# A change to a kernel

A Trainium2 kernel in Tile. Each change is traced through the code before it is run; then its result is given, and at the end why.

## The inputs

From the reference program:

~~~python
D_MODEL = 1024
BATCH = 1
SEQ = 256
DEPTH = 2
DEC_BATCH = 1
DEC_SEQ = 32
PAST_LEN = 512
CHUNK = 64
QBLK = 128
D_MIX = D_MODEL
A_WIDTH = D_MIX // 2
A_HEAD_DIM = 64
A_HEADS = A_WIDTH // (2 * A_HEAD_DIM)
A_VDIM = 2 * A_HEAD_DIM
ATTN_SCALE = A_HEAD_DIM ** -0.5
B_WIDTH = D_MIX // 4
POOL_WINDOWS = (2, 4, 8, 16)
N_POOL_GROUPS = len(POOL_WINDOWS)
POOL_GROUP = B_WIDTH // N_POOL_GROUPS
POOL_HIST = max(POOL_WINDOWS) - 1
C_WIDTH = D_MIX // 4
CONV_W = 3
D_FF = 2816
ROPE_THETA = 10000.0
EPS = 1e-6
NEG_INF = -1e30
D_IN = 3 * A_WIDTH + B_WIDTH + 3 * C_WIDTH
SPLITS = [A_WIDTH, 2 * A_WIDTH, 3 * A_WIDTH, 3 * A_WIDTH + B_WIDTH,
          3 * A_WIDTH + B_WIDTH + C_WIDTH, 3 * A_WIDTH + B_WIDTH + 2 * C_WIDTH]
kernel_name = 'hybrid_stream_diffattn_pool_conv_step'
F32 = jnp.float32
_drawn_inputs = setup_inputs
def setup_inputs(seed: int = 0) -> dict:
    key = jax.random.key(seed)
    ks = jax.random.split(key, 32)
    def nrm(k, shape, s):
        return jax.random.normal(k, shape, F32) * s
    def gain(k, shape):
        return 1.0 + 0.1 * jax.random.normal(k, shape, F32)
    return {
        'x_prompt': nrm(ks[0], (BATCH, SEQ, D_MODEL), 1.0),
        'x_sample': nrm(ks[1], (DEC_BATCH, DEC_SEQ, D_MODEL), 1.0),
        'cache_k': nrm(ks[2], (DEPTH, DEC_BATCH, PAST_LEN, A_HEADS, 2 * A_HEAD_DIM), 1.0),
        'cache_v': nrm(ks[3], (DEPTH, DEC_BATCH, PAST_LEN, A_HEADS, A_VDIM), 1.0),
        'state_pool': nrm(ks[4], (DEPTH, DEC_BATCH, POOL_HIST, B_WIDTH), 1.0),
        'state_conv': nrm(ks[5], (DEPTH, DEC_BATCH, CONV_W - 1, C_WIDTH), 1.0),
        'norm_ffn1': gain(ks[6], (DEPTH, D_MODEL)),
        'ffn1_gate': nrm(ks[7], (DEPTH, D_MODEL, D_FF), D_MODEL ** -0.5),
        'ffn1_up': nrm(ks[8], (DEPTH, D_MODEL, D_FF), D_MODEL ** -0.5),
        'ffn1_down': nrm(ks[9], (DEPTH, D_FF, D_MODEL), D_FF ** -0.5),
        'norm_mix': gain(ks[10], (DEPTH, D_MODEL)),
        'w_in': nrm(ks[11], (DEPTH, D_MODEL, D_IN), D_MODEL ** -0.5),
        'lambda_q1': nrm(ks[12], (DEPTH, A_HEAD_DIM), 0.1),
        'lambda_k1': nrm(ks[13], (DEPTH, A_HEAD_DIM), 0.1),
        'lambda_q2': nrm(ks[14], (DEPTH, A_HEAD_DIM), 0.1),
        'lambda_k2': nrm(ks[15], (DEPTH, A_HEAD_DIM), 0.1),
        'subln': gain(ks[16], (DEPTH, A_VDIM)),
        'pool_w': nrm(ks[17], (DEPTH, N_POOL_GROUPS, POOL_GROUP, POOL_GROUP), POOL_GROUP ** -0.5),
        'pool_scale': gain(ks[18], (DEPTH, B_WIDTH)),
        'conv_w': nrm(ks[19], (DEPTH, CONV_W, C_WIDTH), CONV_W ** -0.5),
        'w_out': nrm(ks[20], (DEPTH, D_MIX, D_MODEL), D_MIX ** -0.5),
        'norm_ffn2': gain(ks[21], (DEPTH, D_MODEL)),
        'ffn2_gate': nrm(ks[22], (DEPTH, D_MODEL, D_FF), D_MODEL ** -0.5),
        'ffn2_up': nrm(ks[23], (DEPTH, D_MODEL, D_FF), D_MODEL ** -0.5),
        'ffn2_down': nrm(ks[24], (DEPTH, D_FF, D_MODEL), D_FF ** -0.5),
        'final_norm': gain(ks[25], (D_MODEL,)),
    }
def setup_inputs(seed=0):
    import zlib
    import numpy as np
    out = dict(_drawn_inputs(seed))
    spreads = {}
    factors = {}
    for name, (base, spread) in spreads.items():
        noise = np.random.default_rng([zlib.crc32(name.encode()), seed]).standard_normal(out[name].shape)
        drawn = base * np.exp(spread * noise) if base else spread * noise
        out[name] = __import__('jax').numpy.asarray(drawn.astype(out[name].dtype))
    for name, factor in factors.items():
        out[name] = (out[name] * factor).astype(out[name].dtype)
    return out
~~~

## The kernel

This version passes the check below. Parts that the changes do not touch are left out, as marked.

~~~python
import math
from contextlib import ExitStack
import numpy as np
import concourse.bass as bass
import concourse.tile as tile
from concourse import mybir
from concourse.masks import make_identity
F32 = mybir.dt.float32
F32R = mybir.dt.float32r
I32 = mybir.dt.int32
AF = mybir.ActivationFunctionType
ALU = mybir.AluOpType
AX = mybir.AxisListType
ET = mybir.EngineType
PSUM = bass.MemoryType.PSUM
P = 128
D = 1024
KD = D // P
SEQ = 256
DEC = 32
T = SEQ + DEC
PAST = 512
DEPTH = 2
DFF = 2816
KF = DFF // P
H = 4
HD = 64
HIST = 15
EPS = 1e-6
NEG = -1e30
# ... lines 31 to 43 stand in the diff
C_PSC = C_SUB + DEPTH
C_CW = C_PSC + 2 * DEPTH
C_SP = C_CW + 6 * DEPTH
C_SC = C_SP + 2 * DEPTH * HIST
NPAR = C_SC + 2 * DEPTH * 2
# ... lines 49 to 57 left out
def tile_step(ctx, tc, xT, head, w_gu, w_dn, w_in, w_out, rest, ck, cvp,
              yT, kT_o, vT_o, pool_o, conv_o):
    nc = tc.nc
    V, S, G, PE = nc.vector, nc.scalar, nc.gpsimd, nc.tensor
    const = ctx.enter_context(tc.tile_pool(name="const", bufs=1))
    xp = ctx.enter_context(tc.tile_pool(name="xp", bufs=1))
# ... lines 64 to 72 stand in the diff
        chunks += [w_dn[l, 0, j] for j in range(KF // 2)]
        chunks += [w_in[l, j] for j in range(10)]
        chunks += [w_out[l, j] for j in range(4)]
        chunks += [w_gu[l, 1, j] for j in range(KF)]
        chunks += [w_dn[l, 1, j] for j in range(KF // 2)]
    raw, whl = {}, {}
    pos = [0, 0]
    def load_to(n):
        while pos[0] <= min(n, len(chunks) - 1):
            t = raws.tile([P, RAW], F32, tag="raw", name="raw")[:, 0:CH]
# ... lines 83 to 86 left out
    def split_to(n):
        while pos[1] <= min(n, len(chunks) - 1):
            i = pos[1]
            r = raw.pop(i)
            r3 = r.rearrange("p (a b) -> p a b", b=P)
            pieces = []
            for a in range(2):
                wh = wsp.tile([P, 8, P], F32R, tag="wh", name="wh")
                wl = wsp.tile([P, 8, P], F32R, tag="wl", name="wl")
                src = r3[:, 8 * a:8 * a + 8, :]
                S.activation(wh, src, AF.Copy)
                V.tensor_tensor(wl, src, wh.bitcast(F32), ALU.subtract)
                pieces.append((wh, wl))
# ... lines 100 to 102 left out
    def next_chunk():
# ... lines 104 to 107 left out
        return whl.pop(i)
# ... lines 109 to 114 left out
    def load_head(n):
        t = raws.tile([P, RAW], F32, tag="raw", name="raw")
# ... lines 117 to 121 left out
        if n == 0:
            G.tensor_copy(gains, t[:, 0:KD])
            g01.append(t[:, 0:2])
        for a in range(2):
            o = KD + a * HK
            hx.append(t[:, o:o + T])
            hw.append(t[:, o + T:o + HK].rearrange("p (a b) -> p a b", b=P))
# ... lines 129 to 137 left out
    pw_t = rest_t[:, R_PW:].rearrange("p (a d) -> p a d", d=P)
    def load_params(after):
        S.activation(rest_t[:, 0:1], after, AF.Copy)
        nc.sync.dma_start(rest_t, rest)
# ... lines 142 to 148 stand in the diff
    ident = const.tile([P, P], F32, tag="ident", name="ident")
    make_identity(nc, ident)
    mhalf = const.tile([P, 3], F32, tag="mhalf", name="mhalf")
    G.memset(mhalf, -0.5)
# ... lines 153 to 155 left out
    def operands(k, g):
# ... lines 157 to 161 left out
        else:
            S.activation(xh[k], x, AF.Copy, scale=gc)
        V.scalar_tensor_tensor(xl[k], x, gc, xh[k].bitcast(F32), ALU.mult, ALU.subtract)
    def square(k, x=None):
        sq = tmp.tile([P, T], F32, tag=("ssum" if k == 0 else "sq"), name="sq")
        S.activation(sq, xs[k] if x is None else x, AF.Square)
        if k == 0:
            ssum[0] = sq
        else:
# ... lines 171 to 177 stand in the diff
        V.tensor_scalar(a, ps[:, 0:3], 1.0 / D, EPS, ALU.mult, ALU.add)
        return diag(a)
    def diag(a):
        r = tmp.tile([P, 3], F32, tag="rs_r", name="rs_r")
        G.tensor_tensor(r, a, mhalf, ALU.pow)
        dg = tmp.tile([P, T], F32, tag="rs_d", name="rs_d", bufs=1)
        for b, (_, o, n) in enumerate(TB):
# ... lines 185 to 197 stand in the diff
        sh = tmp.tile([P, T], I32, tag="rs_u", name="rs_u", bufs=1)
        V.tensor_scalar(sh, a.bitcast(I32), 1, None, ALU.logical_shift_right)
        y = tmp.tile([P, T], I32, tag="rs_y", name="rs_y", bufs=1)
        V.tensor_scalar(y, sh, -1.0, float(0x5f3759df), ALU.mult, ALU.add)
# ... lines 202 to 209 left out
    def mm3(acc, w, b, mh, ml, first, last):
        wh, wl = w[b // 8]
        b = b % 8
        PE.matmul(acc, wh[:, b, :], mh, start=first, stop=False)
# ... lines 214 to 220 stand in the diff
    def lambda_sums():
        lp = tmp.tile([P, T], F32, tag="t1", name="lam_p")[:, 0:DEPTH * 2 * HD].rearrange("p (a d) -> p a d", d=HD)
        la = lam_in.rearrange("o (a b) d -> o a b d", b=2)
        V.tensor_tensor(lp, la[:, :, 0, :], la[:, :, 1, :], ALU.mult)
# ... lines 225 to 235 left out
    def first_tiles(hp):
        a6 = [acc_tile()[:, :T] for _ in range(4)]
        sc = ps_s.tile([P, 2, 512], F32, tag="sc", name="sc")
        a6 += [sc[:, 0, :T], sc[:, 1, :T]]
        pieces = []
        def split(k, a, b):
            if a == 0:
                pieces.append(tuple(wsp.tile([P, 8, P], F32R, tag=t, name=t) for t in ("wh", "wl")))
# ... lines 244 to 247 left out
        def part(k, j, t):
            wh, wl = pieces[k]
            w, x = ((wh, xh), (wh, xl), (wl, xh))[t]
            for q in range(2):
                PE.matmul(a6[2 * j + q], w[:, 2 * j + q, :], x[k], start=k == 0 and t == 0,
                          stop=k == KD - 1 and t == 2)
        with tc.manual_schedule(engines={ET.Activation, ET.DVE, ET.SP}):
# ... lines 255 to 281 left out
            for j in range(HEAD):
# ... lines 283 to 288 left out
                early.append((j, out))
        return early
    def ffn(g_next, first, last):
        with tc.tile_pool(name="hp", bufs=1) as hp:
# ... lines 293 to 295 left out
            def evac(j, a2):
                ag, au = a2
# ... lines 298 to 309 left out
            for j in range(HEAD if first else 0, KF):
# ... lines 311 to 315 left out
                if j == 2:
                    sc = ps_s.tile([P, 2, 512], F32, tag="sc", name="sc")
                    a2 = [sc[:, 0, :], sc[:, 1, :]]
                else:
                    a2 = [acc_tile() for _ in range(2)]
                for k in range(KD):
                    for q in range(2):
                        mm3(a2[q][:, :T], w, 2 * k + q, xh[k], xl[k], k == 0, k == KD - 1)
# ... lines 324 to 332 left out
                if j < 2:
                    early.append((j, a2))
# ... lines 335 to 338 left out
                evac(j, a2)
            w = None
            for m in range(KD):
                acc = acc_tile()
# ... lines 343 to 356 left out
                if last:
                    S.activation(close.yg[:, m, :], xs[m], AF.Copy, scale=par_t[:, 6 * KD + m:6 * KD + m + 1])
                if last and m == 0:
                    S.activation(act0, xs[0][:, 0:1], AF.Sqrt, scale=0.0)
    def mixer(l, g_next):
        with tc.tile_pool(name="mp", bufs=1) as mp, tc.tile_pool(name="mt", bufs=2) as mt, \
# ... lines 363 to 375 left out
            sms = mp.tile([P, 4], F32, tag="sms", name="sms")
            hcR = {}
            yc = {}
            R = [None]
# ... lines 380 to 392 stand in the diff
            def start(g):
                t = [clock[0] + LAG, None, g]
                tasks.append(t)
                advance(t, t[0])
                return t
            def advance(t, at):
                stage[0] = stage[1] = at
                need = next(t[2], None)
                if need is None:
# ... lines 402 to 424 stand in the diff
                while True:
                    todo = min(((ready_at(t), n) for n, t in enumerate(tasks)), default=(never, 0))
                    if todo[0] > clock[0]:
                        return
                    issue(tasks[todo[1]], todo[0])
            def finish_task(t):
                while t in tasks:
                    at = ready_at(t)
                    others = [(ready_at(o), n) for n, o in enumerate(tasks) if o is not t and not o[1][1]]
                    first = min(others, default=(never, 0))
                    if first[0] < at:
                        issue(tasks[first[1]], first[0])
                    else:
                        issue(t, at)
            def finish_tasks():
                while tasks:
                    at, n = min((ready_at(t), n) for n, t in enumerate(tasks))
                    assert at < never
                    issue(tasks[n], at)
            def finish_until(keys):
                while any(k not in done for k in keys):
# ... lines 446 to 451 stand in the diff
            class Costed:
                def __init__(self, eng, name):
                    self.eng, self.name = eng, name
                def __getattr__(self, op):
                    f = getattr(self.eng, op)
                    def call(out, *a, **kw):
# ... lines 458 to 467 stand in the diff
                            c = 0.15
                        charge(self.name, c)
                        return f(out, *a, **kw)
                    return call
# ... lines 472 to 478 stand in the diff
                r3 = raw.pop(i).rearrange("p (a b) -> p a b", b=P)
                whl[i] = []
                pos[1] = i + 1
                for a in range(2):
                    wh = wsp.tile([P, 8, P], F32R, tag="wh", name="wh")
                    wl = wsp.tile([P, 8, P], F32R, tag="wl", name="wl")
                    whl[i].append((wh, wl))
                    for b in range(0, 8, SPLIT):
                        src, sl = r3[:, 8 * a + b:8 * a + b + SPLIT, :], slice(b, b + SPLIT)
                        yield wait()
                        S.activation(wh[:, sl, :], src, AF.Copy)
                        yield wait()
                        V.tensor_tensor(wl[:, sl, :], src, wh[:, sl, :].bitcast(F32), ALU.subtract)
            def chunk():
                i = cur[0]
# ... lines 494 to 509 stand in the diff
                dg = tmp.tile([P, T], F32, tag="rs_d", name="rs_d", bufs=1)
# ... lines 511 to 523 stand in the diff
                    b = a ^ 1
                    S.activation(zw[32 * a:32 * a + 32, :], acc[32 * b:32 * b + 32, :T], AF.Copy)
# ... lines 526 to 531 stand in the diff
                    V.tensor_tensor(kT[h], z[:, :SEQ], zw[:, :SEQ], ALU.add)
                    V.tensor_tensor(kts[:, h, PAST:], z[:, SEQ:], zw[:, SEQ:], ALU.add)
                    nc.sync.dma_start(kT_o[l, h, :, 0:SEQ], kT[h])
                    nc.sync.dma_start(kT_o[l, h, :, SEQ:T], kts[:, h, PAST:])
                    mark(("k", h))
                else:
                    V.tensor_tensor(qT[h], z, zw, ALU.add)
                    mark(("q", h))
            def val(acc, h):
# ... lines 541 to 565 stand in the diff
                yield wait("sc", 1.3, ("k", h))
                sc = ps_s.tile([P, 2, 512], F32, tag="sc", name="sc")
                for c in range(2):
                    r = slice(64 * c, 64 * c + 64)
                    PE.matmul(sc[:, c, 0:256], qT[h][r, 128:256], kT[h][r, 0:256], start=True, stop=True)
                    PE.matmul(sc[:, c, 256:384], qT[h][r, 0:128], kT[h][r, 0:128], start=True, stop=True)
                yield wait()
                for c in range(2):
                    V.memset(sc[0:64, c, 64:448].rearrange("p (a b) -> p a b", b=128)[:, 1:3, 0:64], NEG)
                nm = mt.tile([P, 4], F32, tag="nm", name="nm")
                V.tensor_reduce(nm[:, 0:2], sc[:, :, 256:384], AX.X, ALU.max)
                V.tensor_reduce(nm[:, 2:4], sc[:, :, 0:256], AX.X, ALU.max)
                V.tensor_scalar(nm, nm, -0.125, None, ALU.mult)
                yield wait()
                e = mt.tile([P, 2, 384], F32, tag="e", name="e")
                sm = mt.tile([P, 4], F32, tag="sm", name="sm")
                for c in range(2):
                    S.activation(e[:, c, 256:384], sc[:, c, 256:384], AF.Exp, scale=0.125,
                                 bias=nm[:, c:c + 1], accum_out=sm[:, 2 * c:2 * c + 1])
                    S.activation(e[:, c, 0:256], sc[:, c, 0:256], AF.Exp, scale=0.125,
                                 bias=nm[:, 2 + c:3 + c], accum_out=sm[:, 2 * c + 1:2 * c + 2])
                release("sc")
                yield wait()
                fr = mt.tile([P, 2], F32, tag="fr", name="fr")
                V.reciprocal(fr, sm[:, 2:4])
                V.scalar_tensor_tensor(fr, fr, nlam[:, l:l + 1], sm[:, 0:2], ALU.mult, ALU.mult)
                a = e[:, 0, :]
                V.scalar_tensor_tensor(a[:, 256:384], e[:, 1, 256:384], fr[:, 0:1], e[:, 0, 256:384],
                                       ALU.mult, ALU.add)
# ... lines 595 to 610 stand in the diff
                PE.matmul(o[:, P:2 * P], aT[:, 128:256], vtk[:, 1, es], start=False, stop=True)
                yield from finish(o, sm[:, 0:2], 2, lambda t: t[:, h, 0:SEQ], ("m", h))
            def finish(o, s1, n, dst, key):
                yield wait()
                on = mt.tile([P, 2, P], F32, tag="on", name="on")
                ssq = mt.tile([P, 2], F32, tag="ssq", name="ssq")
                for b in range(n):
                    S.activation(on[:, b, :], o[:, b * P:(b + 1) * P], AF.Square, accum_out=ssq[:, b:b + 1])
                t = mt.tile([P, 2], F32, tag="nf", name="nf")
                V.scalar_tensor_tensor(t[:, :n], s1, EPS, s1, ALU.mult, ALU.mult)
                yield wait()
                V.scalar_tensor_tensor(t[:, :n], ssq[:, :n], 1.0 / P, t[:, :n], ALU.mult, ALU.add)
                yield wait()
                f = mt.tile([P, 2], F32, tag="nf2", name="nf2")
                G.tensor_tensor(f[:, :n], t[:, :n], mhalf[:, :n], ALU.pow)
# ... lines 626 to 634 stand in the diff
                src = tp[:, 0:n * P]
                dh, dl = dst(mh), dst(ml)
                if len(dh.shape) == 3:
                    src = src.rearrange("p (h t) -> p h t", h=H)
# ... lines 639 to 653 stand in the diff
                        for c in range(2):
                            r = slice(64 * c, 64 * c + 64)
                            PE.matmul(dst[c][32 * h:32 * h + 32, 0:n], qT[h][r, SEQ:T], kts[r, h, k0:k0 + n],
                                      start=True, stop=True)
                yield wait()
# ... lines 659 to 665 stand in the diff
                V.tensor_tensor(nm[:, 0:2], nm[:, 0:2], nm[:, 2:4], ALU.max)
                V.tensor_scalar(nm[:, 0:2], nm[:, 0:2], -0.125, None, ALU.mult)
                yield wait()
                for c in range(2):
                    S.activation(es_t[:, c, 0:PAST], sc[:, c, :], AF.Exp, scale=0.125, bias=nm[:, c:c + 1],
                                 accum_out=sms[:, c:c + 1])
                release("sc")
                for c in range(2):
                    S.activation(es_t[:, c, PAST:], sn[:, c, :], AF.Exp, scale=0.125, bias=nm[:, c:c + 1],
                                 accum_out=sms[:, 2 + c:3 + c])
                yield wait()
                V.tensor_tensor(sms[:, 0:2], sms[:, 0:2], sms[:, 2:4], ALU.add)
                fr = mt.tile([P, 1], F32, tag="frs", name="frs")
                V.reciprocal(fr, sms[:, 1:2])
                V.scalar_tensor_tensor(fr, fr, nlam[:, l:l + 1], sms[:, 0:1], ALU.mult, ALU.mult)
                a = es_t[:, 0, :]
# ... lines 682 to 700 stand in the diff
                        vv = cvt[:, b, h * P:(h + 1) * P] if b < 4 else vsm[:, h * P:(h + 1) * P]
                        PE.matmul(o[32 * h:32 * h + 32, 0:P], aT[kk, b, 32 * h:32 * h + 32], vv,
                                  start=b == 0, stop=b == 4)
                yield from finish(o, sms[:, 0:1], 1, lambda t: t[:, 0:H, SEQ:T], "ms")
            def pool(acc, g):
                L = HIST + SEQ + HIST + DEC
                e = mt.tile([P, L], F32, tag="ext", name="ext")
                G.memset(e[:, 0:HIST], 0.0)
                c0 = C_SP + (l * 2 + g) * HIST
# ... lines 710 to 720 stand in the diff
                    lag = 2
                else:
                    G.tensor_tensor(w2[:, 3:], w[:, 3:], w[:, 1:L - 2], ALU.add)
                    G.tensor_tensor(w[:, 7:], w2[:, 7:], w2[:, 3:L - 4], ALU.add)
                    yield wait()
                    lag = 8
                V.scalar_tensor_tensor(w2[:, HIST:], w[:, HIST - lag:L - lag], con_t[:, K_UP:K_UP + 1],
                                       w[:, HIST:], ALU.mult, ALU.add)
                V.tensor_tensor(w2[:, HIST:HIST + 16], w2[:, HIST:HIST + 16],
                                con_t[:, K_COR + 16 * g:K_COR + 16 * g + 16], ALU.mult)
                d = mt.tile([P, T], F32, tag="pd", name="pd")
                iw = con_t[:, K_INVW + g:K_INVW + g + 1]
                V.scalar_tensor_tensor(d[:, :SEQ], w2[:, HIST:HIST + SEQ], iw, e[:, HIST:HIST + SEQ],
                                       ALU.mult, ALU.subtract)
# ... lines 735 to 741 stand in the diff
                S.activation(mh[:, 4 + g, :], yp[:, :T], AF.Copy, scale=sc)
# ... lines 743 to 753 stand in the diff
                e = mt.tile([P, L], F32, tag="ext", name="cext")
                G.memset(e[:, 0:2], 0.0)
                c0 = C_SC + (l * 2 + g) * 2
                G.tensor_copy(e[:, 2 + SEQ:4 + SEQ], par_t[:, c0:c0 + 2])
                b = times_R(acc, "cgR")
                V.tensor_tensor(e[:, 2:2 + SEQ], b[:, :SEQ], hcR[g][:, :SEQ], ALU.mult)
                V.tensor_tensor(e[:, 4 + SEQ:], b[:, SEQ:], hcR[g][:, SEQ:], ALU.mult)
# ... lines 761 to 767 stand in the diff
                V.scalar_tensor_tensor(y[:, 2:], e[:, 1:L - 1], cw[1], y[:, 2:], ALU.mult, ALU.add)
                V.scalar_tensor_tensor(y[:, 2:], e[:, 2:], cw[2], y[:, 2:], ALU.mult, ALU.add)
                yc[g] = y
                mark(("y", g))
            def gate(acc, g):
# ... lines 773 to 775 left out
                m = mt.tile([P, T], F32, tag="pd", name="cm")
# ... lines 777 to 783 left out
            def after(mi, acc):
# ... lines 785 to 791 left out
                    start(val(acc, mi - 8))
                    if mi == 11:
                        start(val_s())
# ... lines 795 to 800 stand in the diff
                else:
# ... lines 802 to 807 stand in the diff
                xl[m] = xp.tile([P, T], F32R, tag=f"xl{m}", name=f"xl{m}")
                S.activation(xh[m], xs[m], AF.Copy, scale=gc)
                sq = tmp.tile([P, T], F32, tag=("ssum" if m == 0 else "sq"), name="sq")
# ... lines 811 to 814 left out
                    ssum[0] = sq
                else:
                    V.tensor_tensor(ssum[0], ssum[0], sq, ALU.add)
# ... lines 818 to 824 stand in the diff
                    if q == 1 and k == 2:
                        st = start(stats())
            for q in range(2):
                k = KD - 1
                main(a2[q][:, :T], w, q * KD + k, xh[k], xl[k], False, True)
            finish_task(st)
            for q in range(2):
                after(IN_ORDER[q], a2[q])
            if l == 0:
                lambdas()
            for i in range(2, 20, 2):
                w = chunk()
                if i == 4:
                    nc.sync.dma_start(kts[:, :, 0:PAST], ck[l])
# ... lines 839 to 850 stand in the diff
                    w = chunk()
                finish_until([("m", k) for k in ks] + (["ms"] if 0 in ks else []))
                for q in range(4):
                    for a, k in enumerate(ks):
                        main(acc4[q][:, :T], w, (n % 2) * 8 + 2 * q + a, mh[:, k, :], ml[:, k, :],
                             k == order[0], k == order[-1])
                    if n == 3:
                        start(residual(q, acc4[q]))
            S.activation(act0, mh[:, 7, 0:1].bitcast(F32), AF.Silu, scale=0.0)
# ... lines 860 to 870 stand in the diff
            self.yt = [yp.tile([P, D], F32, tag=f"yt{b}", name=f"yt{b}") for b in range(3)]
        def sums(self, c, sq):
# ... lines 873 to 879 stand in the diff
        def finish(self, acc):
            with tc.manual_schedule(engines={ET.Activation, ET.DVE, ET.SP}):
                self.finish_all(acc)
        def finish_all(self, acc):
            m = KD - 1
            sq = tmp.tile([P, T], F32, tag="sq", name="sq")
            for lo, hi in ((0, P), (P, 2 * P), (2 * P, T)):
                V.scalar_tensor_tensor(xs[m][:, lo:hi], acc[:, lo:hi], 0.5, xs[m][:, lo:hi], ALU.mult, ALU.add)
# ... lines 888 to 894 stand in the diff
                for m in ms:
                    o = m % 4 * P
                    PE.transpose(half[b][m // 4][:, o:o + P], self.yg[:, m, t0:t0 + P], ident)
# ... lines 898 to 902 left out
            s, r, t = (yp.tile([P, 3], F32, tag=f"rl_{n}", name=f"rl_{n}") for n in "srt")
            V.scalar_tensor_tensor(self.a, self.ps[:, 3:6], 0.25 / D, self.a, ALU.mult, ALU.add)
# ... lines 905 to 909 left out
            def out(b, lo, hi):
# ... lines 911 to 913 left out
                S.activation(dst[:, 0, :], half[b][0][p, lo:hi], AF.Copy, scale=r[p, b:b + 1])
                V.tensor_scalar(dst[:, 1, :], half[b][1][p, lo:hi], r[p, b:b + 1], None, ALU.mult)
# ... lines 916 to 922 left out
    for l in range(DEPTH):
        ffn(3 * l + 1, l == 0, False)
        mixer(l, 3 * l + 2)
        if l + 1 == DEPTH:
            yp = ctx.enter_context(tc.tile_pool(name="yp", bufs=1))
# ... lines 928 to 936 left out
def _consts():
    half = HD // 2
    inv = np.power(np.float32(10000.0), -np.arange(half, dtype=np.float32) / np.float32(half)).astype(np.float32)
# ... lines 940 to 955 left out
def _pack(i):
# ... lines 957 to 960 left out
    def gu(g, u):
        w = np.stack([g, u], axis=1).reshape(DEPTH, 2, KD, P, KF, P)
        return w.transpose(0, 4, 3, 2, 1, 5).reshape(DEPTH, KF, P, CH)
    def dn(w):
        w = w.reshape(DEPTH, KF, P, KD, P).transpose(0, 2, 3, 1, 4)
        return w.reshape(DEPTH, P, KF // 2, CH).transpose(0, 2, 1, 3)
# ... lines 967 to 973 left out
    w = i['w_in'].reshape(DEPTH, KD, P, 20, P).transpose(0, 3, 2, 1, 4)[:, IN_ORDER]
    w_in = w.reshape(DEPTH, 10, 2, P, KD, P).transpose(0, 1, 3, 2, 4, 5).reshape(DEPTH, 10, P, CH)
    w = i['w_out'].reshape(DEPTH, KD, P, KD, P).transpose(0, 3, 2, 1, 4)
    w1 = w[:, :4][:, :, :, OUT_ORDER].reshape(DEPTH, 4, P, 2, 2, 2, P)
    w1 = w1.transpose(0, 3, 2, 4, 1, 5, 6).reshape(DEPTH, 2, P, CH)
    w2 = w[:, 4:].reshape(DEPTH, 2, 2, P, KD, P).transpose(0, 1, 3, 2, 4, 5).reshape(DEPTH, 2, P, CH)
    w_out = np.concatenate([w1, w2], axis=1)
    cols = []
    for l in range(DEPTH):
        for n in ('norm_ffn1', 'norm_mix', 'norm_ffn2'):
            cols.append(i[n][l].reshape(KD, P).T)
    cols.append(i['final_norm'].reshape(KD, P).T)
    cols.append(i['subln'].T)
    cols.append(i['pool_scale'].reshape(DEPTH * 2, P).T)
    cols.append(i['conv_w'].reshape(DEPTH * 6, P).T)
    cols.append(i['state_pool'][:, 0].reshape(DEPTH, HIST, 2, P).transpose(3, 0, 2, 1).reshape(P, -1))
    cols.append(i['state_conv'][:, 0].reshape(DEPTH, 2, 2, P).transpose(3, 0, 2, 1).reshape(P, -1))
# ... lines 991 to 1004 left out
def kernel(**inputs):
    import concourse.bacc as _bacc
    from concourse.bass_utils import run_bass_kernel_spmd as _run
    nc = _bacc.Bacc("TRN2", target_bir_lowering=False, num_devices=1)
    arrays, args = {}, []
    for name, a in _pack(inputs).items():
        a = np.ascontiguousarray(a)
        arrays[f"in_{name}"] = a
        args.append(nc.dram_tensor(f"in_{name}", a.shape, mybir.dt.from_np(a.dtype), kind="ExternalInput").ap())
    for n, (shape, dt) in enumerate(_OUTS):
        args.append(nc.dram_tensor(f"out_{n}", shape, dt, kind="ExternalOutput").ap())
    with tile.TileContext(nc) as tc, ExitStack() as ctx, tc.manual_schedule(engines={mybir.EngineType.PE}):
        tile_step(ctx, tc, *args)
# ... lines 1018 to 1026 left out
~~~

## The check

Each version is built for the chip and then run in the instruction-level simulator with its race detector on. The run must end, and the outputs must be finite and agree with the reference within bounds. A version can fail by a data race, a semaphore race, a deadlock, NaN or inf, wrong values, a read of memory that it has not written, or a refusal by the build. The simulator fills memory that was never written with NaN and refuses most reads of bytes that still belong to an earlier tile. Tile gives a tile its slot at its first write; tiles of one tag take their slots in the order in which the code first writes them, while other ready work may be reordered; a deadlock over slots is found when the kernel is built.

## Change 1, to the kernel above

~~~diff
--- before.py
+++ after.py
@@ -31,13 +31,14 @@
 CH = 2048
 WARM = 7
 HEAD = 3
+LOGX = []
 LATE = 5
 UNIT = 2 * P
 HK = T + HEAD * UNIT
 RAW = KD + 2 * HK
 SPLIT = 4
 WINDOWS = (2, 4, 8, 16)
-IN_ORDER = [0, 4, 8, 1, 5, 9, 2, 6, 10, 3, 7, 11, 14, 15, 12, 18, 13, 19, 16, 17]
+IN_ORDER = [12, 13, 0, 4, 8, 1, 5, 9, 2, 6, 10, 3, 7, 11, 14, 18, 15, 19, 16, 17]
 OUT_ORDER = [4, 5, 0, 1, 2, 3, 6, 7]
 NG = 7 * KD
 C_SUB = NG
@@ -64,9 +65,15 @@
     raws = ctx.enter_context(tc.tile_pool(name="raws", bufs=3))
     wsp = ctx.enter_context(tc.tile_pool(name="wsp", bufs=5))
     tmp = ctx.enter_context(tc.tile_pool(name="tmp", bufs=2))
-    ps_a = ctx.enter_context(tc.tile_pool(name="ps_a", bufs=4, space=PSUM))
+    ps_b = ctx.enter_context(tc.tile_pool(name="ps_b", bufs=1, space=PSUM))
     ps_s = ctx.enter_context(tc.tile_pool(name="ps_s", bufs=1, space=PSUM))
-    ps_t = ctx.enter_context(tc.tile_pool(name="ps_t", bufs=2, space=PSUM))
+    turn_of = {"acc": [0, 1, 2, 3], "tp": [4, 5]}
+    def bank(i, name):
+        return ps_b.tile([P, 512], F32, tag=f"b{i}", name=name)
+    def next_bank(kind, name):
+        ids = turn_of[kind]
+        ids.append(ids.pop(0))
+        return bank(ids[-1], name)
     chunks = []
     for l in range(DEPTH):
         chunks += [w_gu[l, 0, j] for j in range(KF)]
@@ -142,7 +149,7 @@
         S.activation(xall[:, 0, 0:1], after, AF.Copy)
         nc.sync.dma_start(xall, xT)
     def warm_up(n):
-        warm = ps_a.tile([P, 512], F32, tag="acc", name="warm")
+        warm = next_bank("acc", "warm")
         for _ in range(n):
             PE.matmul(warm[:, 0:P], ones, ones, start=True, stop=True)
     warm_up(WARM)
@@ -171,7 +178,7 @@
             V.tensor_tensor(ssum[0], ssum[0], sq, ALU.add)
     TB = ((0, 0, P), (P, 0, P), (T - P, SEQ - T + P, DEC))
     def stats_a():
-        ps = ps_t.tile([P, 512], F32, tag="tp", name="ps_ss")
+        ps = next_bank("tp", "ps_ss")
         for b, (t0, _, _) in enumerate(TB):
             PE.matmul(ps[:, b:b + 1], ssum[0][:, t0:t0 + P], ones[:, 0:1], start=True, stop=True)
         a = tmp.tile([P, 3], F32, tag="rs_a", name="rs_a")
@@ -185,13 +192,13 @@
             V.tensor_scalar(dg[:, b * P:b * P + n], ident[:, o:o + n], r[:, b:b + 1], None, ALU.mult)
         return dg
     def stats_b(dg):
-        ps = ps_t.tile([P, 512], F32, tag="tp", name="ps_r")
+        ps = next_bank("tp", "ps_r")
         PE.matmul(ps[:, :T], ones, dg, start=True, stop=True)
         R = tmp.tile([P, T], F32, tag="R", name="R")
         V.tensor_copy(R, ps[:, :T])
         return R
     def stats_wide():
-        ps = ps_t.tile([P, 512], F32, tag="tp", name="ps_w")
+        ps = next_bank("tp", "ps_w")
         PE.matmul(ps[:, :T], ones, ssum[0], start=True, stop=True)
         a = tmp.tile([P, T], F32, tag="rs_d", name="rs_w", bufs=1)
         V.tensor_scalar(a, ps[:, :T], 1.0 / D, EPS, ALU.mult, ALU.add)
@@ -214,7 +221,7 @@
         PE.matmul(acc, wl[:, b, :], mh, start=False, stop=False)
         PE.matmul(acc, wh[:, b, :], ml, start=False, stop=last)
     def acc_tile():
-        return ps_a.tile([P, 512], F32, tag="acc", name="acc")
+        return next_bank("acc", "acc")
     nlam = const.tile([P, DEPTH], F32, tag="nlam", name="nlam")
     gsub = const.tile([P, DEPTH], F32, tag="gsub", name="gsub")
     lam_s = const.tile([P, DEPTH * 2], F32, tag="lam_s", name="lam_s")
@@ -380,13 +387,19 @@
             done = {}
             tasks = []
             clock = [0.0]
-            free = {"sc": [0.0], "tp": [0.0, 0.0]}
+            free = {"sc": [0.0], "tp": [0.0] * 6}
+            held = {}
+            got = [0]
+            spare = [1]
             never = 1e9
             busy = {"act": 0.0, "dve": 0.0, "pool": 0.0}
             stage = [0.0, 0.0]
             LAG = 0.2
             MARGIN = 1.1
             def charge(eng, cost):
+                import sys as _s
+                _l=_s._getframe(2).f_code.co_name
+                LOGX.append((l, eng, max(busy[eng], stage[0]), cost, _l, clock[0]))
                 t = max(busy[eng], stage[0]) + cost
                 busy[eng] = t
                 stage[1] = max(stage[1], t)
@@ -402,23 +415,42 @@
                     tasks.remove(t)
                 else:
                     t[0], t[1] = stage[1] + LAG + need[0], need
+            def opening(res):
+                return sorted(free[res])[spare[0] if res == "tp" else 0]
             def ready_at(t):
                 _, res, _, dep = t[1]
                 at = t[0]
                 if dep is not None:
                     at = max(at, done.get(dep, never) + LAG)
-                return max(at + MARGIN, min(free[res])) if res else at
+                return max(at + MARGIN, opening(res)) if res else at
             def issue(t, at):
                 _, res, cost, _ = t[1]
                 if res:
+                    LOGX.append((l,'PE',at,cost,t[2].__name__+' clk%.1f'%clock[0],0))
                     slots = free[res]
-                    slots[slots.index(min(slots))] = never
+                    got[0] = slots.index(min(slots))
+                    slots[got[0]] = never
                     clock[0] = max(clock[0], at) + cost
                     at = clock[0]
                 advance(t, at)
-            def release(res):
-                slots = free[res]
-                slots[slots.index(never)] = stage[1] + LAG
+            def taken(name):
+                b = bank(got[0], name)
+                held[id(b)] = (got[0], b)
+                return b
+            def take(name):
+                while min(free["tp"]) >= never:
+                    at, n = min((ready_at(t), n) for n, t in enumerate(tasks))
+                    assert at < never
+                    issue(tasks[n], at)
+                clock[0] = max(clock[0], min(free["tp"]))
+                got[0] = free["tp"].index(min(free["tp"]))
+                free["tp"][got[0]] = never
+                return taken(name)
+            def release(b):
+                if b == "sc":
+                    free["sc"][0] = stage[1] + LAG
+                else:
+                    free["tp"][held.pop(id(b))[0]] = stage[1] + LAG
             def mark(key):
                 done[key] = stage[1]
             def poll():
@@ -446,6 +478,7 @@
                     at, n = min((ready_at(t), n) for n, t in enumerate(tasks))
                     assert at < never
                     issue(tasks[n], at)
+                LOGX.append((l,'UN',clock[0],max([0]+[done[k] for k in keys]),str(keys)+str([round(done[k],1) for k in keys]),0))
                 clock[0] = max([clock[0]] + [done[k] for k in keys])
             def wait(res=None, cost=0.0, dep=None):
                 return (0.0, res, cost, dep)
@@ -458,10 +491,9 @@
                         n = max(a[0].free_size() if a and hasattr(a[0], "free_size") else 0, out.free_size())
                         if self.name == "act":
                             src = a[0]
-                            c = (0.05 if src.space == PSUM else 0.1) + n / 1200.0 + (0.1 if "accum_out" in kw else 0.0)
-                            c += sum(0.05 for x in ("scale", "bias") if hasattr(kw.get(x), "free_size"))
+                            c = 0.17 + n / 1200.0 + (0.1 if "accum_out" in kw else 0.0)
                         elif self.name == "dve":
-                            c = 0.07 + n / 960.0
+                            c = max(0.18, 0.07 + n / 960.0)
                         elif op == "tensor_tensor":
                             c = 0.3 + 0.165 * n if n < 4 else 0.1 + n * 0.0023
                         else:
@@ -472,7 +504,7 @@
             V, S, G = Costed(nc.vector, "dve"), Costed(nc.scalar, "act"), Costed(nc.gpsimd, "pool")
             def main(*a):
                 mm3(*a)
-                clock[0] += 0.369
+                clock[0] += 0.4
                 poll()
             splits = {}
             def split_task(i):
@@ -494,16 +526,20 @@
                 cur[0] += 1
                 load_to(i + 3)
                 if i in splits:
-                    finish_task(splits.pop(i))
+                    _t=splits.pop(i)
+                    if _t in tasks:
+                        finish_task(_t)
+                    LOGX.append((l,'CH',clock[0],stage[1],i,0))
                 w = whl.pop(i)
                 splits[i + 1] = start(split_task(i + 1))
                 return w
             def stats():
-                ps = ps_t.tile([P, 512], F32, tag="tp", name="ps_ss")
+                ps = take("ps_ss")
                 for b, (t0, _, _) in enumerate(TB):
                     PE.matmul(ps[:, b:b + 1], ssum[0][:, t0:t0 + P], ones[:, 0:1], start=True, stop=True)
                 a = tmp.tile([P, 3], F32, tag="rs_a", name="rs_a")
                 V.tensor_scalar(a, ps[:, 0:3], 1.0 / D, EPS, ALU.mult, ALU.add)
+                release(ps)
                 r = tmp.tile([P, 3], F32, tag="rs_r", name="rs_r")
                 G.tensor_tensor(r, a, mhalf, ALU.pow)
                 yield wait()
@@ -511,13 +547,14 @@
                 for b, (_, o, n) in enumerate(TB):
                     V.tensor_scalar(dg[:, b * P:b * P + n], ident[:, o:o + n], r[:, b:b + 1], None, ALU.mult)
                 yield wait()
-                ps = ps_t.tile([P, 512], F32, tag="tp", name="ps_r")
+                ps = take("ps_r")
                 PE.matmul(ps[:, :T], ones, dg, start=True, stop=True)
                 V.tensor_tensor(sinR, con_t[:, K_SIN:K_SIN + T], ps[:, :T], ALU.mult)
                 V.tensor_tensor(cosR, con_t[:, K_COS:K_COS + T], ps[:, :T], ALU.mult)
                 yield wait()
                 R[0] = tmp.tile([P, T], F32, tag="R", name="R")
                 S.activation(R[0], ps[:, :T], AF.Copy)
+                release(ps)
             def rope(acc, h, isk):
                 zw = mt.tile([P, T], F32, tag="zw", name="zw")
                 for a in range(4):
@@ -526,6 +563,7 @@
                 yield wait()
                 z = mt.tile([P, T], F32, tag="z", name="z")
                 V.tensor_tensor(z, acc[:, :T], cosR, ALU.mult)
+                release(acc)
                 G.tensor_tensor(zw, zw, sinR, ALU.mult)
                 yield wait()
                 if isk:
@@ -541,25 +579,26 @@
                 v = mt.tile([P, SEQ], F32, tag="vT", name="vT")
                 V.tensor_tensor(v, acc[:, :SEQ], R[0][:, :SEQ], ALU.mult)
                 V.tensor_tensor(vcat[:, h, :], acc[:, SEQ:T], R[0][:, SEQ:T], ALU.mult)
+                release(acc)
                 nc.sync.dma_start(vT_o[l, h, :, 0:SEQ], v)
                 nc.sync.dma_start(vT_o[l, h, :, SEQ:T], vcat[:, h, :])
                 yield wait("tp", 0.45)
-                tp = ps_t.tile([P, 512], F32, tag="tp", name="tpv")
+                tp = taken("tpv")
                 for b in range(2):
                     PE.transpose(tp[:, b * P:(b + 1) * P], v[:, b * P:(b + 1) * P], ident)
                 yield wait()
                 S.activation(vtk[:, :, h * P:(h + 1) * P],
                              tp[:, 0:SEQ].rearrange("p (b e) -> p b e", b=2), AF.Copy)
-                release("tp")
+                release(tp)
                 mark(("v", h))
             def val_s():
                 yield wait("tp", 0.22)
-                tp = ps_t.tile([P, 512], F32, tag="tp", name="tpvs")
+                tp = taken("tpvs")
                 PE.transpose(tp[:, 0:P], vcat.rearrange("p h t -> p (h t)"), ident)
                 yield wait()
                 for h in range(H):
                     S.activation(vsm[:, h * P:(h + 1) * P], tp[32 * h:32 * h + 32, 0:P], AF.Copy)
-                release("tp")
+                release(tp)
                 mark("vs")
             def attn_p(h):
                 yield wait(dep=("q", h))
@@ -595,16 +634,16 @@
                 V.scalar_tensor_tensor(a[:, 0:256], e[:, 1, 0:256], fr[:, 1:2], e[:, 0, 0:256],
                                        ALU.mult, ALU.add)
                 yield wait("tp", 0.65)
-                tp = ps_t.tile([P, 512], F32, tag="tp", name="tpa")
+                tp = taken("tpa")
                 for b in range(3):
                     PE.transpose(tp[:, b * P:(b + 1) * P], a[:, b * P:(b + 1) * P], ident)
                 yield wait()
                 aT = mt.tile([P, 384], F32, tag="aT", name="aT")
                 S.activation(aT, tp[:, 0:384], AF.Copy)
-                release("tp")
+                release(tp)
                 yield wait(dep=("v", h))
                 yield wait("tp", 0.65)
-                o = ps_t.tile([P, 512], F32, tag="tp", name="o")
+                o = taken("o")
                 es = slice(h * P, (h + 1) * P)
                 PE.matmul(o[:, 0:P], aT[:, 256:384], vtk[:, 0, es], start=True, stop=True)
                 PE.matmul(o[:, P:2 * P], aT[:, 0:128], vtk[:, 0, es], start=True, stop=False)
@@ -626,9 +665,9 @@
                 yield wait()
                 for b in range(n):
                     S.activation(on[:, b, :], o[:, b * P:(b + 1) * P], AF.Copy, scale=f[:, b:b + 1])
-                release("tp")
+                release(o)
                 yield wait("tp", 0.22 * n)
-                tp = ps_t.tile([P, 512], F32, tag="tp", name="tpo")
+                tp = taken("tpo")
                 for b in range(n):
                     PE.transpose(tp[:, b * P:(b + 1) * P], on[:, b, :], ident)
                 yield wait()
@@ -639,15 +678,16 @@
                 S.activation(dh, src, AF.Copy, scale=gsub[:, l:l + 1])
                 yield wait()
                 V.scalar_tensor_tensor(dl, src, gsub[:, l:l + 1], dh.bitcast(F32), ALU.mult, ALU.subtract)
-                release("tp")
+                release(tp)
                 mark(key)
             def attn_s():
                 yield wait(dep=("q", 3))
                 yield wait(dep=("k", 3))
                 yield wait("sc")
                 yield wait("tp")
+                tn = [taken("scn")]
                 yield wait("tp", 1.3)
-                tn = [ps_t.tile([P, 512], F32, tag="tp", name="scn") for _ in range(2)]
+                tn.append(taken("scn"))
                 sc = ps_s.tile([P, 2, 512], F32, tag="sc", name="scs")
                 for dst, k0, n in ((tn, PAST, DEC), ([sc[:, 0, :], sc[:, 1, :]], 0, PAST)):
                     for h in range(H):
@@ -659,7 +699,7 @@
                 sn = mt.tile([P, 2, DEC], F32, tag="sn", name="sn", bufs=1)
                 for c in range(2):
                     S.activation(sn[:, c, :], tn[c][:, 0:DEC], AF.Copy)
-                    release("tp")
+                    release(tn[c])
                 nm = mt.tile([P, 4], F32, tag="nms", name="nms")
                 V.tensor_reduce(nm[:, 0:2], sc, AX.X, ALU.max)
                 V.tensor_reduce(nm[:, 2:4], sn, AX.X, ALU.max)
@@ -682,19 +722,19 @@
                 V.scalar_tensor_tensor(a, es_t[:, 1, :], fr, es_t[:, 0, :], ALU.mult, ALU.add)
                 aT = mp.tile([P, 5, P], F32, tag="aTs", name="aTs")
                 yield wait("tp", 0.87)
-                tp = ps_t.tile([P, 512], F32, tag="tp", name="tps")
+                tp = taken("tps")
                 for b in range(4):
                     PE.transpose(tp[:, b * P:(b + 1) * P], a[:, b * P:(b + 1) * P], ident)
                 yield wait("tp", 0.22)
-                tp2 = ps_t.tile([P, 512], F32, tag="tp", name="tps2")
+                tp2 = taken("tps2")
                 PE.transpose(tp2[:DEC, 0:P], a[:, PAST:], ident)
                 S.activation(aT[:, 0:4, :], tp.rearrange("p (b q) -> p b q", b=4), AF.Copy)
                 S.activation(aT[:DEC, 4, :], tp2[:DEC, 0:P], AF.Copy)
-                release("tp")
-                release("tp")
+                release(tp)
+                release(tp2)
                 yield wait(dep="vs")
                 yield wait("tp", 1.5)
-                o = ps_t.tile([P, 512], F32, tag="tp", name="os")
+                o = taken("os")
                 for b in range(5):
                     for h in range(H):
                         kk = slice(0, P) if b < 4 else slice(0, DEC)
@@ -710,11 +750,12 @@
                 G.tensor_copy(e[:, HIST + SEQ:2 * HIST + SEQ], par_t[:, c0:c0 + HIST])
                 V.tensor_tensor(e[:, HIST:HIST + SEQ], acc[:, :SEQ], R[0][:, :SEQ], ALU.mult)
                 V.tensor_tensor(e[:, 2 * HIST + SEQ:], acc[:, SEQ:T], R[0][:, SEQ:], ALU.mult)
+                release(acc)
                 nc.sync.dma_start(pool_o[l, g, 0], e[:, SEQ:SEQ + HIST])
                 nc.sync.dma_start(pool_o[l, g, 1], e[:, L - HIST:L])
                 yield wait()
-                w = mt.tile([P, L], F32, tag="ws", name="ws")
-                w2 = mt.tile([P, L], F32, tag="ws2", name="ws2")
+                w = mt.tile([P, L], F32, tag="ws", name="ws", bufs=1)
+                w2 = mt.tile([P, L], F32, tag="ws2", name="ws2", bufs=1)
                 G.tensor_tensor(w[:, 1:], e[:, 1:], e[:, :L - 1], ALU.add)
                 if g == 0:
                     yield wait()
@@ -735,7 +776,7 @@
                 V.scalar_tensor_tensor(d[:, SEQ:], w2[:, 2 * HIST + SEQ:], iw, e[:, 2 * HIST + SEQ:],
                                        ALU.mult, ALU.subtract)
                 yield wait("tp", 0.48)
-                yp = ps_t.tile([P, 512], F32, tag="tp", name="yp")
+                yp = taken("yp")
                 PE.matmul(yp[:, :T], pw_t[:, l * 2 + g, :], d, start=True, stop=True)
                 yield wait()
                 sc = par_t[:, C_PSC + l * 2 + g:C_PSC + l * 2 + g + 1]
@@ -743,11 +784,12 @@
                 yield wait()
                 V.scalar_tensor_tensor(ml[:, 4 + g, :], yp[:, :T], sc, mh[:, 4 + g, :].bitcast(F32),
                                        ALU.mult, ALU.subtract)
-                release("tp")
+                release(yp)
                 mark(("m", 4 + g))
             def times_R(acc, tag):
                 t = mt.tile([P, T], F32, tag=tag, name=tag, bufs=1)
                 V.tensor_tensor(t, acc[:, :T], R[0], ALU.mult)
+                release(acc)
                 return t
             def conv(acc, g):
                 L = 2 + SEQ + 2 + DEC
@@ -761,7 +803,7 @@
                 nc.sync.dma_start(conv_o[l, g, 0], e[:, SEQ:SEQ + 2])
                 nc.sync.dma_start(conv_o[l, g, 1], e[:, L - 2:L])
                 yield wait()
-                y = mt.tile([P, L], F32, tag="ws", name="cy")
+                y = mt.tile([P, L], F32, tag=f"cy{g}", name="cy", bufs=1)
                 cw = [par_t[:, C_CW + l * 6 + j * 2 + g:C_CW + l * 6 + j * 2 + g + 1] for j in range(3)]
                 S.activation(y[:, 2:], e[:, 0:L - 2], AF.Copy, scale=cw[0])
                 yield wait()
@@ -795,6 +837,7 @@
                 elif mi < 14:
                     start(pool(acc, mi - 12))
                 elif mi < 16:
+                    stage[0] = stage[1] = clock[0] + LAG
                     hcR[mi - 14] = times_R(acc, f"hcR{mi - 14}")
                 elif mi < 18:
                     start(gate(acc, mi - 16))
@@ -802,6 +845,7 @@
                     start(conv(acc, mi - 18))
             def residual(m, acc):
                 V.tensor_tensor(xs[m], acc[:, :T], xs[m], ALU.add)
+                release(acc)
                 yield wait()
                 gc = par_t[:, g_next * KD + m:g_next * KD + m + 1]
                 xh[m] = xp.tile([P, T], F32R, tag=f"xh{m}", name=f"xh{m}")
@@ -818,7 +862,7 @@
             nc.scalar.activation(act0, xl[0][:, 0:1].bitcast(F32), AF.Exp, scale=0.0)
             busy["act"] = 1.3
             w = chunk()
-            a2 = [acc_tile() for _ in range(2)]
+            a2 = [take("acc") for _ in range(2)]
             for q in range(2):
                 for k in range(KD - 1):
                     main(a2[q][:, :T], w, q * KD + k, xh[k], xl[k], k == 0, False)
@@ -839,12 +883,13 @@
                 if i == 8:
                     nc.sync.dma_start(cvt, cvp[l])
                 for q in range(2):
-                    acc = acc_tile()
+                    acc = take("acc")
                     for k in range(KD):
                         main(acc[:, :T], w, q * KD + k, xh[k], xl[k], k == 0, k == KD - 1)
                     after(IN_ORDER[i + q], acc)
             order = OUT_ORDER
-            acc4 = [acc_tile() for _ in range(4)]
+            acc4 = [take("acc") for _ in range(4)]
+            spare[0] = 0
             for n in range(4):
                 ks = order[2 * n:2 * n + 2]
                 if n % 2 == 0:
@@ -860,11 +905,13 @@
             for m in range(4, KD):
                 if m % 2 == 0:
                     w = chunk()
-                acc = acc_tile()
+                acc = take("acc")
                 for k in range(KD):
                     main(acc[:, :T], w, (m % 2) * KD + k, mh[:, k, :], ml[:, k, :], k == 0, k == KD - 1)
                 start(residual(m, acc))
             finish_tasks()
+            ids = sorted(range(6), key=lambda i: free["tp"][i])
+            turn_of["acc"], turn_of["tp"] = ids[:4], ids[4:]
     class Close:
         def __init__(self):
             self.yg = yp.tile([P, KD, T], F32, tag="yg", name="yg")
@@ -873,7 +920,7 @@
             for b, (t0, _, _) in enumerate(TB):
                 PE.matmul(self.ps[:, c + b:c + b + 1], sq[:, t0:t0 + P], ones[:, 0:1], start=True, stop=True)
         def sums_before(self):
-            self.ps = ps_t.tile([P, 512], F32, tag="tp", name="ps_l")
+            self.ps = next_bank("tp", "ps_l")
             self.a = yp.tile([P, 3], F32, tag="rl_a", name="rl_a")
             self.sums(0, ssum[0])
             V.tensor_scalar(self.a, self.ps[:, 0:3], 0.25 / D, 0.25 * EPS, ALU.mult, ALU.add)
@@ -888,7 +935,7 @@
                 S.activation(sq[:, lo:hi], xs[m][:, lo:hi], AF.Square)
             V.tensor_scalar(self.yg[:, m, :], xs[m], par_t[:, 6 * KD + m:6 * KD + m + 1], None, ALU.mult)
             sc = ps_s.tile([P, 2, 512], F32, tag="sc", name="sc")
-            half = [[acc_tile(), acc_tile()], [acc_tile(), ps_t.tile([P, 512], F32, tag="tp", name="yt_p")],
+            half = [[acc_tile(), acc_tile()], [acc_tile(), next_bank("tp", "yt_p")],
                     [sc[:, 0, :], sc[:, 1, :]]]
             def turn(b, ms):
                 t0 = TB[b][0]
~~~

### Trace

1. The diff, hunk by hunk.
 - Constants: a `LOGX` list is added. `IN_ORDER` now begins 12, 13 and ends 14, 18, 15, 19, 16, 17.
 - Pools: `ps_a` (4) and `ps_t` (2) become `ps_b`, tags `b0`..`b5`, one buffer each. `turn_of`, `bank` and `next_bank` are new.
 - `warm_up`, `stats_a`, `stats_b`, `stats_wide`, `acc_tile`, `sums_before` and `finish_all` take banks through `next_bank`.
 - Mixer model: `free["tp"]` has 6 entries. `held`, `got`, `spare`, `opening`, `taken`, `take` and `release(b)` are new. Costs change, and log lines are added.
 - `chunk` calls `finish_task` only if the task is still listed.
 - `stats`, `val`, `val_s`, `attn_p`, `finish`, `attn_s` and `pool` use `taken`/`take`; they and `rope`, `times_R` and `residual` name the bank at release.
 - `pool`: `ws` and `ws2` get `bufs=1`. `conv`: `y` moves from tag `ws` to `cy{g}`, `bufs=1`.
 - `after` sets `stage` for hcR. `spare[0] = 0` comes after `acc4`. `turn_of` is rewritten at the mixer's end.

2. PSUM space. Each `[P, 512]` F32 tile is 2 KiB, one bank: six in `ps_b`, plus `sc` at `[P, 2, 512]`, two banks. That is 8 of the 8 banks that the Trainium skill's PSUM page gives. It fits.

3. `IN_ORDER`. The list holds 0..19 once each (12, 13, 0, 4, 8, 1, 5, 9, 2, 6, 10, 3, 7, 11, 14, 18, 15, 19, 16, 17). `_pack` indexes `w_in` by the same list, so weights and `after(IN_ORDER[i + q], acc)` stay matched. Does pool read R before it exists? `finish_task(st)` runs before the first `after`, and `stats` sets `R[0]` in its last part. hcR[0] (14) precedes conv 18, and hcR[1] (15) precedes 19. This closes.

4. `next_bank` outside the mixer. Ids rotate over four "acc" banks and two "tp" banks, the same reuse distance as the old pools. At the mixer's end `ids` is a permutation of 0..5 split 4 and 2. No bank is in both lists.

5. Bank identity. `issue` sets `got[0]`, then `advance` resumes the generator, whose next statement is `taken(...)` at each printed site. `held[id(b)] = (got[0], b)` keeps the object alive, so its id is not reused. Each printed release follows the last access: `release(acc)` in rope after `z`, in pool after the two V multiplies, `release(o)` after the scaled copies, and `release(tn[c])` after each copy. The omitted part of `gate` cannot be checked.

6. Can `take` run out? attn_s holds `tn[0]` while waiting for a second bank, and holds `tps` while waiting for `tps2`. It is one task. With three of `acc4` taken, attn_s accounts for one more and the remaining two holders need no further bank to release. After `acc4`, `spare[0]` is 0, so the sixth bank serves. `stats` calls `take` with two banks held of six, so its loop body is not entered. This closes.

7. `ws` and `ws2` at one buffer. Both pool tasks are now started back to back: `after(IN_ORDER[0], ..)` is pool(…, 0) and `after(IN_ORDER[1], ..)` is pool(…, 1), with no `poll` between. Do their uses of `w` overlap? The model's times decide the code order.
 - Let D0 be the time when DVE is free for pool 0. The first part has V of n=256 (0.07+0.267=0.337) and n=32 (0.18): 0.517 in all. The G memset and copy cost 0.30. With the two G ops not binding, pool 0 is next ready at D0+0.517+0.2 = D0+0.717.
 - Pool 1's V ops follow pool 0's: ready at D0+1.034+0.2 = D0+1.234.
 - Pool 0 resumes at 0.717. `G.tensor_tensor(w[:, 1:], ...)` has n=317 (L = 15+256+15+32 = 318), cost 0.1+0.729 = 0.829, and ends at 1.546. Since `g == 0` it yields; next ready 1.746.
 - Pool 1 at 1.234 is earlier than 1.746, so it resumes first.

8. Does another load change that order? If G binds, pool 1's ready time is at most 0.3 after pool 0's. If DVE binds it is at most 0.517. Pool 0's second resume is at least 0.829+0.2 = 1.029 after its first. Ready times already set do not move when other tasks charge engines, and `poll`, `finish_task` and `finish_until` all choose the minimum. So the order is fixed: pool 0 writes `w`, then pool 1's whole part, then pool 0's rest.

9. The tile writes in code order.
 - (a) Pool 0: `G.tensor_tensor(w[:, 1:], ...)`, first write of its `ws`.
 - (b) Pool 1: the same line, first write of its own `ws`.
 - (c) Pool 1, no yield between: `G.tensor_tensor(w2[:, 3:], w[:, 3:], w[:, 1:L - 2], ALU.add)`, first write of its `ws2`.
 - (d) Pool 0, after its yield: `lag = 2`, then `V.scalar_tensor_tensor(w2[:, HIST:], w[:, HIST - lag:L - lag], ..., w[:, HIST:], ...)`. This is the last read of pool 0's `w` and the first write of its `w2`.

10. Waits. (b) needs the only `ws` slot, still pool 0's until (d) has read it. Could the scheduler merely move (d) forward, since it is on VectorE and (b) is on GpSimd? (d) is itself the first write of pool 0's `ws2` tile. Tiles of one tag are first written in code order, and (c) comes before (d) in tag `ws2`, so (d) needs (c) done and pool 1's `w2` released. (c) reads pool 1's `w`, written by (b). Hence (b) waits for (d), (d) for (c), (c) for (b): a cycle. With two buffers each, (b) and (d) would have had their own slots; the change removed them for both tags.

11. Does the cycle need `ws2`? Even were it allotted otherwise, (b) is a write ahead of pool 0's last read of the slot. The `ws2` order removes the way out by reordering. The suspicion is followed to failure.

12. `conv` with `cy{g}`: each g has its own tag, one tile per g per mixer pool. `y` is read by `gate` later, and no second tile of that tag comes. Conv no longer competes for `ws`. SBUF change per partition: two 1272-byte buffers leave and two 1168-byte ones arrive (L=292), so no growth.

13. Log lines and costs. `_getframe(2)` from `charge` is the caller of `call`, which exists. `t[2].__name__` exists on a generator. `l` is the mixer's argument. They emit no instructions; the costs only move the interleaving, and step 8 holds for these values.

14. Weighing. Banks, order and R close. The `ws`/`ws2` cycle stands in the first mixer, on every schedule, and slot deadlocks are found at build. No earlier refusal or race was found. Forecast: a deadlock between pool(0) and pool(1) over the single `ws` and `ws2` slots.

Verdict before the run: it deadlocks (chance of passing: 5 in 100).

### Result

The version deadlocked.

~~~text
DeadlockException: Deadlock detected!
Tile ws_2638 (needed by I-2640, InstTensorTensor from kernel.py::502) is waiting for a slot of tag 'ws' (without tag= or offset=, a tile's tag is its name) of pool 'mt' (bufs=1); all of that tag's slots are held by ws_2632.
Tile raw_2711 (needed by I-2712, InstDMACopy from kernel.py::91) is waiting for a slot of tag 'raw' (without tag= or offset=, a tile's tag is its name) of pool 'raws' (bufs=3); all of that tag's slots are held by raw_2418, raw_2513, raw_2613.
If the tiles on a line above must be live at the same time, raise bufs= for their tag or give some of them another tag.
  line 1063, in kernel: with tile.TileContext(nc) as tc, ExitStack() as ctx, tc.manual_schedule(engines={mybir.EngineType.PE}):
~~~

## Trying a fix

Steps 7 to 10 found it: ws_2638, needed by I-2640, is pool 1's `w`; ws_2632, in the only slot (bufs=1), is pool 0's. The raw_2711 line likely follows. Pool 1 must start `w` after pool 0's last use of `w` and `w2`; ordering needs no extra SBUF.

~~~diff
--- before.py
+++ after.py
@@ -754,5 +754,5 @@
                 nc.sync.dma_start(pool_o[l, g, 0], e[:, SEQ:SEQ + HIST])
                 nc.sync.dma_start(pool_o[l, g, 1], e[:, L - HIST:L])
-                yield wait()
+                yield wait(dep=("w", 0) if g else None)
                 w = mt.tile([P, L], F32, tag="ws", name="ws", bufs=1)
                 w2 = mt.tile([P, L], F32, tag="ws2", name="ws2", bufs=1)
@@ -776,4 +776,5 @@
                 V.scalar_tensor_tensor(d[:, SEQ:], w2[:, 2 * HIST + SEQ:], iw, e[:, 2 * HIST + SEQ:],
                                        ALU.mult, ALU.subtract)
+                mark(("w", g))
                 yield wait("tp", 0.48)
                 yp = taken("yp")
~~~

Pool 0 marks `("w", 0)` only after both `d` multiplies, its last reads of `w2`; pool 1 cannot resume earlier, so every first write of `ws` and `ws2` follows the former tile's uses in code order. Pool 0 waits on nothing of pool 1, and `never` is chosen last, so the model cannot stall. Space is unchanged. The remaining risk is a later slot cycle or race, hidden so far, since the new bank order and costs move other tasks. Chance of passing: 77 in 100.

The patched version passed the check.

The run confirms that ordering pool 1 behind pool 0 removes the deadlock with both tags still at `bufs=1`; the patched version was not run on a chip. The patch cures the fault by keeping the two tasks' middle parts from interleaving in the code; with one slot of `ws`, their `w` tiles could not both be live in any case. "Pool 1 must start `w` after pool 0's last use of `w` and `w2`" is too strong: writing `w` needs only pool 0's last read of `w`. Removing the yield under `if g == 0` is another, untested place.

## Why change 1 failed

The deciding rule is the check's own: tiles of one tag are first written in the order in which the code writes them. That is why VectorE cannot get ahead with pool 0's `w2` and so free its `w`. The one-slot limit comes from `bufs=1` in the change. Before the change, `mt` gave each of these two tags two slots, and 12 and 13 stood apart in `IN_ORDER`.

On a chip. The build stops while the instructions are being ordered, so no program exists and nothing reaches a chip.

The trace in hindsight. Steps 7 to 10 decided it, and their numbers hold. One clause of step 8 is too wide: `finish_task` does not always choose the minimum, since it passes over other tasks that wait for a resource (`not o[1][1]`). The two pool tasks wait for none at these yields, so their order stands. The message confirms the `ws` pair; it does not name `ws2`, whose part rests on the first-write rule. The bank doubts of steps 4 to 6 are settled for the simulator by the patched version, which keeps that scheme and the new `IN_ORDER`. Step 5 left the unprinted part of `gate` open, and the pass shows no fault there.

To carry over. When a tag of a helper that runs as interleaved tasks is cut to one slot, or the starting order of such tasks changes, list the first writes and last reads of every such tag in the order in which the tasks resume. Two tasks that each use two single-slot tags deadlock if, in code order, the second writes both between the first's two writes, the second's use of its second tile depends on its first tile, and the first still reads its first tile in the write of its second or in work that depends on that write.
